# A change to a kernel

A Trainium2 kernel in Tile. Each change is traced through the code before it is run; then its result is given, and at the end why.

## The inputs

From the reference program:

~~~python
D_MODEL = 1024
BATCH = 1
SEQ = 2048
DEPTH = 2
N_MEM = 256
N_MIXERS = 2
N_A = (DEPTH + 1) // 2
N_B = DEPTH // 2
MIX_WIDTH = D_MODEL
MEM_HEADS = 4
MEM_HEAD_DIM = MIX_WIDTH // 4 // MEM_HEADS
MEM_WIDTH = MEM_HEADS * MEM_HEAD_DIM
MIXER_WIDTH = MIX_WIDTH - MEM_WIDTH
GLA_HEADS = 4
GLA_DV = MIXER_WIDTH // GLA_HEADS
GLA_DK = GLA_DV // 2
GLA_HK = GLA_HEADS * GLA_DK
GLA_GATE_RANK = 16
GLA_GATE_TAU = 16.0
GLA_CHUNK = 64
GLA_IN = 2 * GLA_HK + MIXER_WIDTH + GLA_GATE_RANK + MEM_WIDTH + MIX_WIDTH
DIL_GROUPS = ((128, 1), (512, 4), (2048, 16))
DIL_HEADS = 6
DIL_HEAD_DIM = MIXER_WIDTH // DIL_HEADS
DIL_IN = len(DIL_GROUPS) * 3 * MIXER_WIDTH + MEM_WIDTH + MIX_WIDTH
ROPE_THETA = 500000.0
ROPE_DIM = DIL_HEAD_DIM // 4
NORM_EPS = 1e-6
kernel_name = "hybrid_gla_dilated_memxattn"
_drawn_inputs = setup_inputs
def setup_inputs(seed: int = 0) -> dict:
    key = jax.random.key(seed)
    ks = jax.random.split(key, 16)
    f32 = jnp.float32
    nrm = lambda k, shape, scale: jax.random.normal(k, shape, f32) * scale
    return {
        "x": nrm(ks[0], (BATCH, SEQ, D_MODEL), 1.0),
        "mem": nrm(ks[1], (BATCH, N_MEM, D_MODEL), 1.0),
        "mem_norm_w": 1.0 + nrm(ks[2], (D_MODEL,), 0.02),
        "norm_w": 1.0 + nrm(ks[3], (DEPTH, D_MODEL), 0.02),
        "w_memkv": nrm(ks[4], (DEPTH, D_MODEL, 2 * MEM_WIDTH), D_MODEL ** -0.5),
        "w_out": nrm(ks[5], (DEPTH, MIX_WIDTH, D_MODEL), MIX_WIDTH ** -0.5),
        "w_in_a": nrm(ks[6], (N_A, D_MODEL, GLA_IN), D_MODEL ** -0.5),
        "w_gate_up": nrm(ks[7], (N_A, GLA_GATE_RANK, GLA_HK), GLA_GATE_RANK ** -0.5),
        "b_gate": nrm(ks[8], (N_A, GLA_HK), 0.1),
        "gla_norm_w": 1.0 + nrm(ks[9], (N_A, GLA_DV), 0.02),
        "w_in_b": nrm(ks[10], (N_B, D_MODEL, DIL_IN), D_MODEL ** -0.5),
        "final_norm_w": 1.0 + nrm(ks[11], (D_MODEL,), 0.02),
    }
def setup_inputs(seed=0):
    import zlib
    import numpy as np
    out = dict(_drawn_inputs(seed))
    spreads = {}
    factors = {'mem_norm_w': 8.0,
     'norm_w': 3.057,
     'b_gate': 2.872,
     'gla_norm_w': 5.984,
     'final_norm_w': 2.829}
    for name, (base, spread) in spreads.items():
        noise = np.random.default_rng([zlib.crc32(name.encode()), seed]).standard_normal(out[name].shape)
        drawn = base * np.exp(spread * noise) if base else spread * noise
        out[name] = __import__('jax').numpy.asarray(drawn.astype(out[name].dtype))
    for name, factor in factors.items():
        out[name] = (out[name] * factor).astype(out[name].dtype)
    return out
~~~

## The kernel

This version passes the check below. Parts that the changes do not touch are left out, as marked.

~~~python
import math
from contextlib import ExitStack
import concourse.bass as bass
import concourse.tile as tile
from concourse import mybir
F32 = mybir.dt.float32
F32R = mybir.dt.float32r
F16 = mybir.dt.float16
BF16 = mybir.dt.bfloat16
I32 = mybir.dt.int32
AF = mybir.ActivationFunctionType
ALU = mybir.AluOpType
AX = mybir.AxisListType
P = 128
T = 2048
D = 1024
KT = 8
NB = 16
EPS = 1e-6
HA = 4
DK = 96
DV = 192
NMEM = 256
SQ = 2.0 ** -16
SP = 2.0 ** 14
LSP = math.log(SP)
NEG = -3.0e38
GROUPS = ((1, 16), (4, 4), (16, 1))
SUMS_AT = (6, 8, 10, 12, 13, 14)
SWAP = [(i + 16) % 32 for i in range(32)]
def trunk(ctx, tc, a, out):
    nc = tc.nc
    PE, V, A, G, SY = nc.tensor, nc.vector, nc.scalar, nc.gpsimd, nc.sync
    uid = [0]
    def tl(pool, shape, dt, tag):
        uid[0] += 1
        return pool.tile(shape, dt, name=f"{tag}_{uid[0]}", tag=tag)
    def pool(name, bufs=1, side="left", space=None):
        kw = {"space": space} if space is not None else {"side": side}
        return tc.tile_pool(name=name, bufs=bufs, **kw)
    PS = bass.MemoryType.PSUM
    ps_mm = ctx.enter_context(pool("ps_mm", 2, space=PS))
    ps_tr = ctx.enter_context(pool("ps_tr", 2, space=PS))
    ps_g = ctx.enter_context(pool("ps_g", 2, space=PS))
    ps_o = ctx.enter_context(pool("ps_o", 1, space=PS))
# ... lines 46 to 48 left out
    sp = ctx.enter_context(pool("small", 4))
    stg = ctx.enter_context(pool("stg", 1))
    def bank(p_):
        return tl(p_, [P, 512], F32, p_.name)
    def cload(name, shape, dt=F32, src=None):
        t = tl(cp, shape, dt, name)
        SY.dma_start(t, a[name] if src is None else src)
        return t
# ... lines 57 to 64 left out
    def col(n=1):
        ncol[0] += n
        return cols[:, ncol[0] - n:ncol[0]]
# ... lines 68 to 75 left out
    def bcast_row(ap, n):
        return bass.AP(tensor=ap.tensor, offset=ap.offset, ap=[[0, P], [1, n]])
    def pow2(dst_s, dst_inv, src, lo, target):
        e = tl(sp, [P, 1], F32, "p2e")
        V.tensor_scalar(out=e, in0=src, scalar1=lo, scalar2=None, op0=ALU.max)
        V.tensor_scalar(out=e.bitcast(I32), in0=e.bitcast(I32), scalar1=0x7F800000,
                        scalar2=None, op0=ALU.bitwise_and)
        V.tensor_scalar(out=dst_inv, in0=e, scalar1=1.0 / target, scalar2=None, op0=ALU.mult)
        V.reciprocal(dst_s, dst_inv)
    def colsum(src):
        t = bank(ps_tr)
        PE.matmul(t[:, 0:1], ones, src, start=True, stop=True)
        return t[:, 0:1]
    def norm_scale(raw, junk, cps, dve_sq=False):
        rm = tl(sp, [P, 2], F32, "rm")
        for i in range(2):
# ... lines 92 to 108 left out
        return s, inv
    def load_w(wt, srcs, n, invh, staging, tag, cps, dve_sq=False):
        raw = tl(staging, [P, KT, n], F32, tag)
        for c0, ap in srcs:
# ... lines 113 to 125 left out
    def load_w256(ap, invh, wpool, spool=None, cps=None):
        wt = tl(wpool, [P, 2, KT, 256], F16, "w")
        return wt, load_w(wt, [(0, ap)], 256, invh, spool or stg, "stg", cps or ps_tr)
    def rstd_of(ss, n, dim):
        t = tl(sp, [P, n], F32, f"rs{n}")
        A.activation(out=t, in_=ss, func=AF.Ln, scale=1.0 / dim, bias=eps)
        A.activation(out=t, in_=t, func=AF.Exp, scale=-0.5)
        return t
    def rowss(x, junkp):
        j = tl(junkp, [P, D], BF16, "e")
        ss = tl(sp, [P, 1], F32, "ss")
        A.activation(out=j, in_=x, func=AF.Square, accum_out=ss)
        return ss
    def split_T(src, n, emit):
        for k0 in range(0, n, 4):
            k1 = min(k0 + 4, n)
            t = bank(ps_tr)
            for k in range(k0, k1):
                PE.transpose(t[:, (k - k0) * P:(k - k0 + 1) * P], src[:, k * P:(k + 1) * P], ident)
            emit(k0, k1, t[:, :(k1 - k0) * P])
    def split_P(src, n, hl, pt):
        fl = hl.rearrange("p a n -> p (a n)")
        hi, lo = fl[:, :n], fl[:, n:2 * n]
        A.activation(out=hi, in_=src, func=AF.Copy)
        G.tensor_tensor(out=lo, in0=src, in1=hi, op=ALU.subtract)
        SY.dma_start_transpose(pt[:, :2 * n // P, :], fl[:, :2 * n])
        pf = pt.rearrange("p a n -> p (a n)")
        return pf[:, :n], pf[:, n:2 * n]
    def mm3(o, sh, sl, mh, ml, first, last):
        PE.matmul(o, sh, mh, start=first, stop=False)
        PE.matmul(o, sh, ml, start=False, stop=False)
        PE.matmul(o, sl, mh, start=False, stop=last)
    def proj(o, hT, wt, c0, n):
        for k in range(KT):
            mm3(o, hT[:, 0, k, :], hT[:, 1, k, :], wt[:, 0, k, c0:c0 + n], wt[:, 1, k, c0:c0 + n],
                k == 0, k == KT - 1)
    def mem_kv(i, memT, spools):
# ... lines 163 to 186 left out
        return invs
    def load_mem(i, pl, invs, iq, flip=False):
        kk = tl(pl, [P, 4, 256], F16, f"kk{i}")
        kl = tl(pl, [P, 4, 256], F16, f"kl{i}")
# ... lines 191 to 202 left out
    def split_qm(t, wk):
        q2 = tl(wk, [P, 4, 2, 64], F16, "qm")
        tv = t.rearrange("p (h d) -> p h d", h=4)
        A.activation(out=q2[:, :, 0, :], in_=tv, func=AF.Copy, scale=SQ)
        V.scalar_tensor_tensor(out=q2[:, :, 1, :], in0=tv, scalar=SQ, in1=q2[:, :, 0, :], op0=ALU.mult,
                               op1=ALU.subtract)
        return q2
    def mem_T(q2, wk):
        qmT = tl(wk, [P, 512], F16, "qmT")
        t = tl(ps_tr, [P, 1024], F16, "ps_tr")
        for j in range(4):
            PE.transpose(t[:, j * P:(j + 1) * P], q2[:, j].rearrange("p a d -> p (a d)"), id16)
        V.tensor_copy(qmT, t[:, :512])
        return qmT
# ... lines 217 to 276 left out
    def neg_of(inv):
        t = col()
        V.tensor_scalar(out=t, in0=inv, scalar1=-1.0, scalar2=None, op0=ALU.mult)
        return t
# ... lines 281 to 294 left out
    br_d = [tl(dram, [P, 4, KT, P], F32, f"brd{c}") for c in range(4)]
# ... lines 296 to 299 left out
    cn = pa_ctx.enter_context(pool("cn", 1))
    def norm_w_scaled(i, p_, apply=True):
        nwb = tl(p_, [P, D], F32, f"nwb{i}")
        SY.dma_start(nwb, bcast_row(a["norm_w"][i], D))
# ... lines 304 to 314 left out
    with ExitStack() as c1:
        k1 = c1.enter_context(pool("k1", 2, "right"))
        k2 = c1.enter_context(pool("k2", 1, "right"))
        k0 = c1.enter_context(pool("k0", 1, "right"))
        w1 = c1.enter_context(pool("w1", 1, "right"))
        s1 = c1.enter_context(pool("s1", 1, "right"))
        def load_x(b):
            xt = tl(k1, [P, D], F32, "x")
            SY.dma_start(xt, x[b * P:(b + 1) * P, :])
            return xt
        def lw1(c0, n, spool, tag="stg"):
            wt = tl(w1, [P, 2, KT, n], F16, f"w1_{c0}")
            return wt, load_w(wt, [(0, w_in_a[:, c0:c0 + n])], n, invh0, spool, tag, ps_x, c0 != 1280)
# ... lines 328 to 336 left out
            def emit(k0, k1_, t):
                hi = hT[:, 0, k0:k1_, :].rearrange("p k n -> p (k n)")
                A.activation(out=hi, in_=t, func=AF.Copy, scale=sh0)
                V.scalar_tensor_tensor(out=hT[:, 1, k0:k1_, :].rearrange("p k n -> p (k n)"), in0=t,
                                       scalar=sh0, in1=hi, op0=ALU.mult, op1=ALU.subtract)
# ... lines 342 to 392 left out
        S = tl(k1, [DK, HA, DV], F32, "S")
# ... lines 394 to 437 left out
        def pre_b(hT, r):
            v = r[0]
            p1 = bank(ps_mm)
            proj(p1[:, 0:256], hT, wv0, 0, 256)
            A.activation(out=v[:, 0:256], in_=p1[:, 0:256], func=AF.Copy, scale=iv0)
            proj(p1[:, 256:512], hT, wv1, 0, 256)
            A.activation(out=v[:, 256:512], in_=p1[:, 256:512], func=AF.Copy, scale=iv1)
        def scaled(dst, ps, inv):
            V.scalar_tensor_tensor(out=dst, in0=ps, scalar=inv, in1=dst, op0=ALU.mult, op1=ALU.mult)
        def pre_c(hT, r):
            v, eb, enb, elb, dec = r
            p2 = bank(ps_mm)
            proj(p2[:, 0:256], hT, wk1, 0, 256)
            scaled(enb[:, 128:384], p2[:, 0:256], ik1)
            scaled(elb[:, 128:384], p2[:, 0:256], ik1)
        def pre_d(hT, r):
            v, eb, enb, elb, dec = r
            p3 = bank(ps_mm)
            proj(p3[:, 256:512], hT, wqk, 0, 256)
            scaled(enb[:, 0:128], p3[:, 384:512], iqk)
            scaled(elb[:, 0:128], p3[:, 384:512], iqk)
            scaled(eb[:, 256:384], p3[:, 256:384], iqs[:, 1:2])
            proj(p3[:, 0:256], hT, wq0, 0, 256)
            scaled(eb[:, 0:256], p3[:, 0:256], iqs[:, 0:1])
        def gla1(b, r):
# ... lines 463 to 465 left out
            def heads(t):
                return t.rearrange("p (h n) -> p h n", h=HA)
# ... lines 468 to 483 left out
            AT = ATs[b % 2]
# ... lines 485 to 525 left out
        for b in range(NB):
            S = gla2(b, pres[b][1], aqs[b], S)
# ... lines 528 to 549 left out
                    def emit(k0_, k1_, t, m=m):
                        V.tensor_copy(memT[:, k0_:k1_, m * P:(m + 1) * P], t.rearrange("p (k n) -> p k n", n=P))
# ... lines 552 to 559 left out
    with ExitStack() as c2:
        wo_p = c2.enter_context(pool("wo", 1, "right"))
        k1 = c2.enter_context(pool("a2k1", 2, "right"))
# ... lines 563 to 572 left out
        def a2_q(b):
            hT = tl(k1, [P, 2, KT, P], F16, "hT")
            SY.dma_start(hT, hT_d[b])
            pq = bank(ps_mm)
            proj(pq[:, :256], hT, wqm, 0, 256)
            qm = split_qm(pq[:, :256], k2)
            om = tl(k1, [P, 256], F32, "om")
            mem_pv(mem0, mem_scores(mem0, mem_T(qm, k2), k2, ("mp", "mpt"), mhs), om, ps_g)
            return hT, om
# ... lines 582 to 604 left out
            def emit(k0, k1_, t):
                hi = bT[:, 0, k0:k1_, :].rearrange("p k n -> p (k n)")
                A.activation(out=hi, in_=t, func=AF.Copy)
                V.tensor_tensor(out=bT[:, 1, k0:k1_, :].rearrange("p k n -> p (k n)"), in0=t, in1=hi,
                                op=ALU.subtract)
            split_T(sg, KT, emit)
            return bT
        def a2_out(b, bT, it):
# ... lines 613 to 625 left out
            return xt
        def a2_h2(b, xt):
            r = rstd_of(rowss(xt, k2), 1, D)
            xn = tl(k1, [P, D], F32, "sg")
            V.scalar_tensor_tensor(out=xn, in0=xt, scalar=r, in1=nw1, op0=ALU.mult, op1=ALU.mult)
            def emit(k0, k1_, t):
                tv = t.rearrange("p (k n) -> p k n", n=P)
                hi = h2T[:, 0, k0:k1_, b * P:(b + 1) * P]
                A.activation(out=hi, in_=tv, func=AF.Copy)
                V.tensor_tensor(out=h2T[:, 1, k0:k1_, b * P:(b + 1) * P], in0=tv, in1=hi, op=ALU.subtract)
# ... lines 636 to 646 left out
            def split(t, name, o, eng):
                o = o.rearrange("p a (k n) -> p a k n", k=4)
                A.activation(out=o[:, 0], in_=t, func=AF.Copy)
                eng.tensor_tensor(out=o[:, 1], in0=t, in1=o[:, 0], op=ALU.subtract)
                SY.dma_start(s_d[name][:, i], o)
# ... lines 652 to 677 left out
        xt = None
# ... lines 679 to 692 left out
    turn = [0]
    def mm_bank():
        turn[0] += 1
        return bank(ps_x if turn[0] % 3 == 0 else ps_mm)
    def perm(t, g):
        return t if g == 0 else t.rearrange("p (l f) -> p f l", f=GROUPS[g][0])
    def fold(t, g):
        return t if g == 0 else t.rearrange("p (f l) -> p f l", f=GROUPS[g][0])
    def gdst(t, g, c):
        if g == 0:
            return t[:, c * 512:(c + 1) * 512]
        f = GROUPS[g][0]
        n = 512 // f
        return t.rearrange("p (f l) -> p f l", f=f)[:, :, c * n:(c + 1) * n]
# ... lines 707 to 709 left out
    def wbase(u):
        return u[1] * 2304 + u[0] * 256
    def pair_raw(c0s):
        raw = tl(stg, [P, KT, 256], F32, "stg")
        for j, c0 in enumerate(c0s):
            v = w_in_b[:, c0:c0 + P].rearrange("(k p) n -> p k n", p=P)
            for k0 in (0, 4):
                SY.dma_start(raw[:, k0:k0 + 4, j * P:(j + 1) * P], v[:, k0:k0 + 4, :])
        return dict(raw=raw, w=[], m=len(c0s))
    def pair_norm(d, cps, common=False):
        raw = d["raw"]
        m = d["m"]
        d["w"] = [tl(wp, [P, 2, KT, P], F16, "w") for _ in range(m)]
        rm = tl(sp, [P, 2], F32, "rm")
        for j in range(m):
            A.activation(out=d["w"][j][:, 1].bitcast(BF16), in_=raw[:, :, j * P:(j + 1) * P], func=AF.Square,
                         accum_out=rm[:, j:j + 1])
        n = 1 if common else m
        rb = tl(sp, [P, n], BF16, f"rb{n}")
        if common:
            V.tensor_tensor(out=rb, in0=rm[:, 0:1], in1=rm[:, 1:2], op=ALU.add)
        else:
            V.tensor_copy(rb, rm[:, 0:n])
        tot = bank(cps)[:, 0:n]
        PE.matmul(tot, ones, rb, start=True, stop=True)
        s = tl(sp, [P, n], F32, f"ws{n}")
        A.activation(out=s, in_=tot, func=AF.Ln, bias=tiny)
        A.activation(out=s, in_=s, func=AF.Exp, scale=-0.5, bias=lscale)
# ... lines 738 to 744 left out
    def pair_split(d, j):
        w, r = d["w"][j], d["raw"][:, :, j * P:(j + 1) * P]
        A.activation(out=w[:, 0], in_=r, func=AF.Copy, scale=d["s"][j])
        V.scalar_tensor_tensor(out=w[:, 1], in0=r, scalar=d["s"][j], in1=w[:, 0], op0=ALU.mult, op1=ALU.subtract)
    def proj_t(w, c):
        t = mm_bank()
        cs = slice(c * 512, (c + 1) * 512)
        for k in range(KT):
            mm3(t, w[:, 0, k], w[:, 1, k], h2T[:, 0, k, cs], h2T[:, 1, k, cs], k == 0, k == KT - 1)
        return t
    heads = [((h // 2, g), h % 2) for h in range(6) for g in (2, 1, 0)]
    GATE2 = [7680, 7680 + P]
    def head_cols(n):
        if n == len(heads):
            return GATE2[1:]
        u, i = heads[n]
        return [wbase(u) + i * P, wbase(u) + 768 + i * P]
    with ExitStack() as cv:
# ... lines 763 to 769 left out
        H = T // 2
        Ss = {n: tl(svp, [P, 8, 2, 4, P], F16, n) for n in ("S1", "S2", "S4")}
        def c2(shape=(512,)):
            return tl(c2p, [P, *shape], F32, "c2")
        def quad(i, k, hl, x, n=1):
            t0 = x // 4 * 1024 + i * 512 + x % 4 * P
            return h2T[:, hl, 4 * k:4 * k + 4, t0:t0 + n * P]
        def f32q(i, k, x, eng):
            t = c2((4, P))
            eng.tensor_tensor(out=t, in0=quad(i, k, 0, x), in1=quad(i, k, 1, x), op=ALU.add)
            return t
        def split(t, hi, lo, eng):
            A.activation(out=hi, in_=t, func=AF.Copy)
            eng.tensor_tensor(out=lo, in0=t, in1=hi, op=ALU.subtract)
# ... lines 784 to 796 left out
        def load_s(xs):
            for n, t in Ss.items():
                SY.dma_start(t[:, xs], s_d[n][:, xs])
        def load_s3(x):
            for hl in range(2):
                SY.dma_start(quad(1, 0, hl, x), s_d["S3"][:, x, hl])
        COMBOS = ("B11", "T2", "T1", "T3", "B21", "T4", "B22")
        def set_raw(c0):
            raw = tl(stg, [P, KT, 256], F32, "stg")
            v = w_in_b[:, c0:c0 + 256].rearrange("(k p) n -> p k n", p=P)
            for k0 in (0, 4):
                SY.dma_start(raw[:, k0:k0 + 4, :], v[:, k0:k0 + 4, :])
            src = {f"B{r + 1}{q + 1}": raw[:, 4 * r:4 * r + 4, q * P:(q + 1) * P] for r in range(2) for q in range(2)}
            return dict(raw=raw, src=src, w={}, at=0)
        def set_norm(d, cps):
            d["t"] = tl(wp, [P, 2, 2, 4, P], F16, "w")
            j = d["t"][:, 0].rearrange("p a k n -> p (a k n)").bitcast(BF16).rearrange("p (k n) -> p k n", k=4)
            d["s"], d["inv"] = norm_scale(d["raw"], [j, j], cps)
            V.tensor_tensor(out=d["inv"], in0=d["inv"], in1=invh1, op=ALU.mult)
        def set_diff(d, n):
            x, y = {"T1": ("B12", "B11"), "T2": ("B22", "T1"), "T3": ("B22", "B12"), "T4": ("B21", "T2")}[n]
            d["src"][n] = c2((4, P))
            G.tensor_tensor(out=d["src"][n], in0=d["src"][x], in1=d["src"][y], op=ALU.subtract)
        def set_split(d):
            n = COMBOS[d["at"]]
            if d["at"] in (2, 4, 6):
                d["t"] = tl(wp, [P, 2, 2, 4, P], F16, "w")
            w = d["t"][:, d["at"] % 2]
            d["w"][n] = w
            d["at"] += 1
            A.activation(out=w[:, 0], in_=d["src"][n], func=AF.Copy, scale=d["s"])
            V.scalar_tensor_tensor(out=w[:, 1], in0=d["src"][n], scalar=d["s"], in1=w[:, 0], op0=ALU.mult,
                                   op1=ALU.subtract)
        def sblock(w, cc, sc, side, done):
            ops = {"A11": (0, 0), "A12": (0, 1), "A22": (1, 1), "S3": (1, 0)}
            def product(i, an):
                o = mm_bank()
                wt = w[COMBOS[i]]
                for k in range(4):
                    if an in ops:
                        mv, ov_ = [quad(*ops[an], x, cc * 4, 4)[:, k] for x in range(2)], o
                    else:
                        mv, ov_ = [Ss[an][:, cc * 4:cc * 4 + 4, x, k] for x in range(2)], o.rearrange(
                            "p (a n) -> p a n", a=4)
                    mm3(ov_, wt[:, 0, k], wt[:, 1, k], *mv, k == 0, k == 3)
                return o
            def added(out, ps, e):
                V.scalar_tensor_tensor(out=out, in0=ps, scalar=sc, in1=e, op0=ALU.mult, op1=ALU.add)
# ... lines 845 to 883 left out
        def out_gate(h, c, t):
            e = c2()
            V.tensor_scalar(out=e, in0=t, scalar1=-1.0, scalar2=87.0, op0=ALU.mult, op1=ALU.min)
            A.activation(out=e, in_=e, func=AF.Exp)
            A.activation(out=e, in_=e, func=AF.Ln, bias=one1)
            A.activation(out=e, in_=e, func=AF.Exp, scale=-1.0)
            V.tensor_tensor(out=t, in0=t, in1=e, op=ALU.mult)
            SY.dma_start(sg_d[h][:, c * 512:(c + 1) * 512], t)
        def out_q(c, pr, t):
            qv = tl(c2p, [P, 2, 512], F16, "c2")
            A.activation(out=qv[0:64, 0], in_=t[0:64], func=AF.Copy, scale=SQ)
            A.activation(out=qv[64:128, 1], in_=t[64:128], func=AF.Copy, scale=SQ)
            V.scalar_tensor_tensor(out=qv[64:128, 0], in0=t[0:64], scalar=SQ, in1=qv[0:64, 0],
                                   op0=ALU.mult, op1=ALU.subtract)
            V.scalar_tensor_tensor(out=qv[0:64, 1], in0=t[64:128], scalar=SQ, in1=qv[64:128, 1],
                                   op0=ALU.mult, op1=ALU.subtract)
            SY.dma_start(qm_d[c][:, 2 * pr:2 * pr + 2], qv)
        onats, qms, sds, msg = {}, {}, {}, {}
        def mem_q(p_):
            if p_ < NB:
                qms[p_] = tl(qk_, [P, 512], F16, "qmT")
                SY.dma_start(qms[p_].rearrange("p (j n) -> p j n", j=4),
                             qm_d[p_ // 4][:, :, (p_ % 4) * P:(p_ % 4 + 1) * P])
        def mem_a(p_):
            sds[p_] = mem_scores(mem1, qms.pop(p_), mk, ("mp", "mpt"), ((mk, "mh0"), (mk, "mh1")))
        def mem_b(p_):
            if p_ % 4 == 0:
                onats[p_ // 4] = [tl(mk, [P, 2, 256], F32, f"om{x}") for x in range(2)]
            mem_pv(mem1, sds.pop(p_), onats[p_ // 4][(p_ % 4) // 2][:, p_ % 2, :], ps_o)
        def mem_gate(c):
            msg[c] = [c2(), c2()]
            for pr in range(2):
                SY.dma_start(msg[c][pr], sg_d[6 + pr][:, c * 512:(c + 1) * 512])
        def mem_out(c):
            for pr in range(2):
                sg = msg[c][pr]
                t2 = bank(ps_tr)
                for p_ in range(4):
                    PE.transpose(t2[:, p_ * P:(p_ + 1) * P],
                                 onats[c][p_ // 2][:, p_ % 2, pr * P:(pr + 1) * P], ident)
                V.tensor_tensor(out=sg, in0=t2, in1=sg, op=ALU.mult)
                SY.dma_start(br_d[c][:, :, 6 + pr, :], sg.rearrange("p (n t) -> p n t", n=4))
        sets = [("v", (hp, g), wbase((hp, g)) + 1536) for hp in range(3) for g in (2, 1, 0)]
        sets.insert(1, ("g", 6, 7936))
        sets += [("g", 0, 7168), ("g", 2, 7424)]
        def gate4(c):
            t = proj_t(wg4["w"][0], c)
            e, sg = c2(), c2()
            V.tensor_scalar(out=e, in0=t, scalar1=gneg4, scalar2=87.0, op0=ALU.mult, op1=ALU.min)
            A.activation(out=e, in_=e, func=AF.Exp)
            A.activation(out=e, in_=e, func=AF.Ln, bias=one1)
            A.activation(out=e, in_=e, func=AF.Exp, scale=-1.0)
            V.scalar_tensor_tensor(out=sg, in0=t, scalar=wg4["inv"][0], in1=e, op0=ALU.mult, op1=ALU.mult)
            SY.dma_start(sg_d[4][:, c * 512:(c + 1) * 512], sg)
        def memq(c):
            for pr in range(2):
                out_q(c, pr, proj_t(wq["w"][pr], c))
        wq = pair_raw([6912, 7040])
        pair_norm(wq, ps_g, True)
        for j in range(2):
            pair_split(wq, j)
        mem1 = load_mem(1, mc, kvi[1], wq["inv"][0], True)
        wg4 = pair_raw([GATE2[0]])
        load_s(slice(0, 4))
        memq(1)
        out_q(3, 0, proj_t(wq["w"][0], 3))
        pair_norm(wg4, ps_g)
        pair_split(wg4, 0)
        gneg4 = neg_of(wg4["inv"][0])
# ... lines 953 to 957 left out
        gate4(3)
        load_s(slice(4, 6))
        for x in range(4, 6):
            load_s3(x)
        sums(6)
        memq(0)
        set_norm(cur, ps_g)
        for x in ("T1", "T2", "T3", "T4"):
            set_diff(cur, x)
# ... lines 967 to 976 left out
        after = None
        for n, (kind, key, c0) in enumerate(sets):
# ... lines 979 to 982 left out
            for cc in range(2):
                p_ = n * 2 + cc - 1
                def side(i):
                    if cc == 0 and i == 5:
                        (pair_norm if end else set_norm)(nxt, ps_tr)
                    if not end:
                        if cc == 0 and i in (5, 6):
                            set_diff(nxt, ("T1", "T2")[i - 5])
                        if cc == 1:
# ... lines 992 to 997 left out
                            if i == 4:
                                nx[0] = set_raw(sets[n + 2][2]) if n + 2 < len(sets) else pair_raw(head_cols(0))
                    elif cc == 1 and i < 2:
                        pair_split(nxt, i)
                    if end and cc == 1 and i == 1:
                        nx[0] = pair_raw(head_cols(1))
                    if i == 4:
                        if 0 <= p_ - 1 < NB:
                            mem_b(p_ - 1)
                            if p_ % 4 == 0:
                                mem_gate(p_ // 4 - 1)
                    if i == 5 and 0 <= p_ < NB:
                        mem_a(p_)
                        mem_q(p_ + 1)
                    if i == 1 and 1 < p_ < NB + 2 and p_ % 4 == 1:
                        mem_out(p_ // 4 - 1)
                nx = [None]
                def done(h, c, t):
                    if kind == "v":
                        out_v(key, h, c, t)
                    else:
                        out_gate(key + h, c, t)
# ... lines 1020 to 1030 left out
    masks = {"mw": mw, "mf": mw[:, P:2 * P]}
    rope = [tl(cb, [P, T // 2], F32, f"rope{x}") for x in range(2)]
    for x in range(2):
        for q in range(2):
            for y in range(2):
                SY.dma_start(rope[x][64 * q + 32 * y:64 * q + 32 * y + 32, :], a["rope"][64 * q + 32 * x:64 * q + 32 * x + 32, :])
    gk = c4.enter_context(pool("gk", 1))
    pk = c4.enter_context(pool("pk", 4))
    vp = c4.enter_context(pool("vp", 2))
    bk = c4.enter_context(pool("bk", 1))
    qp = c4.enter_context(pool("qp", 2))
    def load_v(n):
        u, i = heads[n]
        vt = tl(vp, [P, 4, 2, 4, P], F16, "v")
        SY.dma_start(vt, v_d[u[0], u[1], i])
        return vt
    def evac(ts, c, g, dsts, X):
        r0 = 64 * (c // 2)
        for j in range(2):
            A.activation(out=X[r0 + 32 * j:r0 + 32 * j + 32, :], in_=ts[j][0:32, :], func=AF.Copy)
        for j in range(2):
            hi = gdst(dsts[j][:, 0, :], g, c)
            A.activation(out=hi, in_=perm(ts[j], g), func=AF.Copy, scale=SQ)
            V.scalar_tensor_tensor(out=gdst(dsts[j][:, 1, :], g, c), in0=perm(ts[j], g), scalar=SQ, in1=hi,
                                   op0=ALU.mult, op1=ALU.subtract)
    def rope_quad(c, g, dsts, X):
        cs = slice(c * 512, (c + 1) * 512)
        W = tl(bk, [P, 512], F32, "rw")
        V.stream_shuffle(W, X, SWAP)
        G.tensor_tensor(out=W, in0=W, in1=rope[1][:, cs], op=ALU.mult)
        V.tensor_tensor(out=X, in0=X, in1=rope[0][:, cs], op=ALU.mult)
        V.tensor_tensor(out=W, in0=X, in1=W, op=ALU.add)
        hl = X.bitcast(F16).rearrange("p (a n) -> p a n", a=2)
# ... lines 1064 to 1066 left out
        for y in range(2):
            for j in range(2):
                r0 = 64 * y + 32 * j
                for x in range(2):
                    V.tensor_copy(gdst(dsts[j][0:32, x, :], g, c + 2 * y), fold(hl[r0:r0 + 32, x], g))
    def att_scores(hd, step):
        u = hd["u"]
        nph, nb = GROUPS[u[1]]
        q, k_ = hd["qk"]
        sc, nsc = hd["sc"], hd["nsc"]
        js = [step * 2, step * 2 + 1]
        ns = hd["ns"]
        if js[0] % ns == 0:
            hd["st"][js[0] // ns] = tl(sp, [P, 2 * ns], F32, f"st{ns}")
        st = hd["st"][js[0] // ns]
        jc = js[0] % ns
        s = bank(ps_g)
        mx = tl(sp, [P, 2], F32, "mx")
        pm = tl(pk, [P, 512], F32, "pm")
        ws = []
        at = 0
        slots = []
        for jj, j in enumerate(js):
            w = 2 if j % nb > 0 else 1
            ws.append(w)
            o = s[:, at:at + w * P]
            qs = slice(j * P, (j + 1) * P)
            ks = slice((j + 1 - w) * P, (j + 1) * P)
            mm3(o, q[:, 0, qs], q[:, 1, qs], k_[:, 0, ks], k_[:, 1, ks], True, True)
            slots += [(jj, hf, at // P + hf) for hf in range(w)]
            at += w * P
        at = 0
        for jj, w in enumerate(ws):
            V.tensor_tensor_reduce(out=pm[:, at:at + w * P], in0=s[:, at:at + w * P],
                                   in1=masks["mw" if w == 2 else "mf"], scale=1.0,
                                   scalar=NEG, op0=ALU.add, op1=ALU.max, accum_out=mx[:, jj:jj + 1])
            at += w * P
        V.tensor_scalar(out=st[:, jc:jc + 2], in0=mx, scalar1=nsc, scalar2=LSP, op0=ALU.mult, op1=ALU.add)
        at = 0
        for jj, j in enumerate(js):
            p_ = pm[:, at:at + ws[jj] * P]
            at += ws[jj] * P
            A.activation(out=p_, in_=p_, func=AF.Exp, scale=sc, bias=st[:, jc + jj:jc + jj + 1],
                         accum_out=st[:, ns + jc + jj:ns + jc + jj + 1])
        pth, ptl = split_P(pm[:, :at], at, tl(pk, [P, 2, 512], F16, "ph"), tl(pk, [P, 8, P], F16, "pt"))
        runs = []
        for jj, hf, sl in slots:
            kb = js[jj] - ws[jj] + 1 + hf
            if ws == [2, 2] and sl == 2:
                runs[-1][2] += 1
            else:
                runs.append([kb, sl, 1, js[jj] % 4])
        if len(runs) == 3 and ws == [2, 2]:
            runs = [runs[0], runs[2], runs[1]]
        hd["pv"][step] = (pth, ptl, runs)
    def att_pv(hd, step):
        u, vt = hd["u"], hd["v"]
        pth, ptl, runs = hd["pv"].pop(step)
        j2 = step % 2
        if j2 == 0:
            hd["ob"] = bank(ps_o)
        ob = hd["ob"]
        for r_, (kb, sl, n, j) in enumerate(runs):
            x, y = (kb // 4, kb % 4) if u[1] == 0 else (kb % 4, kb // 4)
            cs = slice(sl * P, (sl + n) * P)
            mm3(ob[:, j * P:(j + n) * P], vt[:, x, 0, y], vt[:, x, 1, y], pth[:, cs], ptl[:, cs],
                j2 == 0 and r_ == 0, j2 == 1 and r_ == len(runs) - 1)
        if j2 == 1:
            j4 = step // 2
            osb = tl(*((bk, [P, 512], F32, "rw") if hd["ns"] < 16 and j4 % 2 else (gk, [P, 512], F32, "osb")))
            V.tensor_copy(osb, ob)
            if hd["ns"] == 16:
                SY.dma_start(o_d[hd["h"]][u[1]][:, j4 * 512:(j4 + 1) * 512], osb)
            else:
                hd["osb"][j4] = osb
    def att_stats(hd, x):
        u, h, ns = hd["u"], hd["h"], hd["ns"]
        g = u[1]
        nph, nb = GROUPS[g]
        t = bank(ps_tr)
        PE.transpose(t[:2 * ns, :P], hd["st"][x], ident)
        stT = tl(gk, [32, P], F32, "stT")[0:2 * ns, :]
        n = 16 // nph
        V.tensor_copy(stT.rearrange("p (r l) -> p r l", r=n), t[:2 * ns, :P].rearrange("p (l r) -> p r l", r=n))
        for s_ in range(2):
            rows = stT[s_ * ns:(s_ + 1) * ns, :].rearrange("p (r l) -> p r l", r=n)
            dv = st_d[h][s_, g, :].rearrange("(r f b l) -> f b r l", r=n, f=nph, b=nb)
            if g == 0:
                SY.dma_start(dv[0][x * ns:(x + 1) * ns], rows)
            elif g == 1:
                for p_ in range(nph):
                    SY.dma_start(dv[p_], rows[p_ * 4:(p_ + 1) * 4])
            else:
                SY.dma_start(st_d[h][s_, g, :].rearrange("(q l) -> q l", q=16), stT[s_ * 16:(s_ + 1) * 16, :])
    def prep_load(h, c=None):
        n = P if c is None else 32
        l0 = 0 if c is None else 32 * c
        nm = tl(gk, [16, 3, P], F32, "nm")[:, :, 0:n]
        dn = tl(gk, [16, 3, P], F32, "dn")[:, :, 0:n]
        for s_, t in ((0, nm), (1, dn)):
            SY.dma_start(t, st_d[h][s_].rearrange("g (q l) -> q g l", q=16)[:, :, l0:l0 + n])
        return h, c, n, nm, dn
    def prep_mix(d):
        h, c, n, nm, dn = d
        mn = tl(gk, [16, P], F32, "mn")[:, 0:n]
        V.tensor_tensor(out=mn, in0=nm[:, 0, :], in1=nm[:, 1, :], op=ALU.min)
        V.tensor_tensor(out=mn, in0=mn, in1=nm[:, 2, :], op=ALU.min)
        for g in range(3):
            V.tensor_tensor(out=nm[:, g, :], in0=mn, in1=nm[:, g, :], op=ALU.subtract)
        A.activation(out=nm, in_=nm, func=AF.Exp)
        V.tensor_tensor(out=dn, in0=dn, in1=nm, op=ALU.mult)
        V.tensor_tensor(out=mn, in0=dn[:, 0, :], in1=dn[:, 1, :], op=ALU.add)
        V.tensor_tensor(out=mn, in0=mn, in1=dn[:, 2, :], op=ALU.add)
        V.reciprocal(mn, mn)
        for g in range(3):
            V.scalar_tensor_tensor(out=nm[:, g, :], in0=nm[:, g, :], scalar=fsc[h // 2, g][0:16, :], in1=mn,
                                   op0=ALU.mult, op1=ALU.mult)
        fv = f_d[h].rearrange("c g (q l) -> g q c l", q=16)
        for g in range(3):
            if c is None:
                SY.dma_start(fv[g], nm[:, g, :].rearrange("q (c l) -> q c l", c=4))
            else:
                SY.dma_start(fv[g][:, c], nm[:, g, :])
    def item_og(h, c, osb=None):
        cs = slice(c * 512, (c + 1) * 512)
        sg = tl(bk, [P, 512], F32, "sg")
        SY.dma_start(sg, sg_d[h][:, cs])
        og = tl(gk, [P, 3, 512], F32, "og")
        if h < 5:
            SY.dma_start(og[:, 0, :], o_d[h][0][:, cs])
        SY.dma_start(og[:, 1, :].rearrange("p (f l) -> p f l", f=4), gdst(o_d[h][1], 1, c))
        SY.dma_start(og[:, 2, :].rearrange("p (f l) -> p f l", f=16), gdst(o_d[h][2], 2, c))
        return h, c, sg, og
    def item_fb(h, c):
        fb = tl(gk, [P, 3, 16, 32], F32, "fb")
        src = f_d[h][c, 0, :]
        SY.dma_start(fb.rearrange("p g q l -> p (g q l)"),
                     bass.AP(tensor=src.tensor, offset=src.offset, ap=[[0, P], [1, 1536]]))
        return fb
    def item_mix(it, fb, osb=None):
        h, c, sg, og = it
        o0 = og[:, 0, :] if osb is None else osb
        G.tensor_tensor(out=fb[:, 2], in0=og[:, 2, :].rearrange("p (q l) -> p q l", q=16),
                        in1=fb[:, 2], op=ALU.mult)
        V.tensor_tensor(out=fb[:, 0], in0=o0.rearrange("p (l q) -> p q l", q=16),
                        in1=fb[:, 0], op=ALU.mult)
        f1v = fb[:, 1].rearrange("p (r f) l -> p r f l", f=4)
        G.tensor_tensor(out=f1v, in0=og[:, 1, :].rearrange("p (f l r) -> p r f l", f=4, r=4),
                        in1=f1v, op=ALU.mult)
        acc = fb[:, 0]
        V.tensor_tensor(out=acc, in0=acc, in1=fb[:, 2], op=ALU.add)
        V.tensor_tensor(out=acc, in0=acc, in1=fb[:, 1], op=ALU.add)
        sv = sg.rearrange("p (l q) -> p q l", q=16)
        V.tensor_tensor(out=sv, in0=acc, in1=sv, op=ALU.mult)
        if osb is None:
            SY.dma_start(br_d[c][:, :, h, :], sg.rearrange("p (n t) -> p n t", n=4))
        return sg
    NH = len(heads)
    NS = 8 * NH
    hds, live = {}, {}
    wcur, wnext = cur, nxt
    def gate_silu(t, c):
        sg = tl(bk, [P, 512], F32, "sg2")
        silu(t, 512, [wg5["inv"][0]], [gneg5], sg, bk, "rx")
        SY.dma_start(sg_d[5][:, c * 512:(c + 1) * 512], sg)
    def scores(at):
        att_scores(hds[at // 8], at % 8)
    def pv(at):
        att_pv(hds[at // 8], at % 8)
        if at % 8 == 7 and at // 8 % 3 < 2:
            att_stats(hds.pop(at // 8), 0)
    preps, items = {}, {}
    for s in range(NS):
        n, e = divmod(s, 8)
        if s >= 10:
            scores(s - 10)
# ... lines 1243 to 1245 left out
        if e == 0:
            d = wcur
            sc = col()
            V.tensor_scalar(out=sc, in0=d["inv"][0], scalar1=d["inv"][1],
                            scalar2=(128.0 ** -0.5) / (SQ * SQ), op0=ALU.mult, op1=ALU.mult)
            hds[n] = dict(u=u, h=u[0] * 2 + i, sc=sc, nsc=neg_of(sc), pv={}, st={}, osb={},
                          ns=16 if n + 1 < NH else 4, qk=[tl(qp, [P, 2, T], F16, nm) for nm in ("q", "k")])
            if n > 0:
                wnext = pair_raw(head_cols(n + 1))
        c = (0, 2, 1, 3)[e // 2]
        live[e % 2] = proj_t(d["w"][e % 2], c)
        if e % 4 == 0:
            rx = tl(bk, [P, 512], F32, "rx")
        if e % 2 == 1:
            evac([live[0], live[1]], c, u[1], hds[n]["qk"], rx)
            wcur = wnext
        if e % 4 == 3:
            rope_quad(c % 2, u[1], hds[n]["qk"], rx)
        if e == 2:
            pair_norm(wcur, ps_tr)
        elif 4 <= e < 4 + wcur["m"]:
            pair_split(wcur, e - 4)
        if e == 6:
            hds[n]["v"] = load_v(n)
        h, x = divmod(s - 35, 24)
        if 0 <= h < 5:
            step = 4 if h < 4 else 2
            if x == 0:
                att_stats(hds[3 * h + 2], 0)
                preps[h] = prep_load(h)
            if x == 1:
                prep_mix(preps.pop(h))
            y, z = divmod(x - 5, step)
            if 0 <= y < 4 and z == 0:
                item_mix(*items.pop(y))
            y, z = divmod(x - 3, step)
            if 0 <= y < 4 and z == 0:
                items[y] = (item_og(h, y), item_fb(h, y))
    WSH = [P, 4, 256]
    def wo_raw(j, t):
        SY.dma_start(t, a["w_out"][1, :, j * 256:(j + 1) * 256].rearrange("(k p) n -> p k n", p=P))
        return t
    def wo_split(raw, hi, lo):
        A.activation(out=hi, in_=raw, func=AF.Copy)
        V.tensor_tensor(out=lo, in0=raw, in1=hi.bitcast(F32), op=ALU.subtract)
    last = hds[NH - 1]
    wg5 = wcur
    gneg5 = neg_of(wg5["inv"][0])
    gt = {}
    def gate_half(x):
        c, hf = divmod(x, 2)
        if hf == 0:
            gt[c] = mm_bank()
        w = wg5["w"][0]
        cs = slice(c * 512, (c + 1) * 512)
        for k in range(4 * hf, 4 * hf + 4):
            mm3(gt[c], w[:, 0, k], w[:, 1, k], h2T[:, 0, k, cs], h2T[:, 1, k, cs], k == 0, k == KT - 1)
        if hf == 1:
            gate_silu(gt.pop(c), c)
    raws = {0: wo_raw(0, tl(stg, [P, KT, 256], F32, "stg"))}
    wo0 = [tl(wp, WSH, F32R, "w") for _ in range(4)]
    its, fbs, pre, b5s = {}, {}, {}, {}
    for x in range(14):
        if x < 10:
            scores(NS - 10 + x)
        if x < 13:
            pv(NS - 13 + x)
        c, odd = divmod(x - 4, 2)
        if 0 <= c < 4 and not odd:
            att_stats(last, c)
        if x < 8:
            gate_half(x)
        if 0 <= c < 4:
            if not odd:
                pre[c] = prep_load(5, c)
                its[c] = item_og(5, c)
            else:
                prep_mix(pre.pop(c))
                fbs[c] = item_fb(5, c)
        c, odd = divmod(x - 6, 2)
        if 0 <= c < 4 and not odd:
            sg = item_mix(its.pop(c), fbs.pop(c), last["osb"].pop(c))
            b5s[c] = tl(vp, [P, 2, 512], F32R, "v")
            wo_split(sg, b5s[c][:, 0], b5s[c][:, 1])
        if x in (1, 2):
            kh = x - 1
            wo_split(raws[0][:, 4 * kh:4 * kh + 4], wo0[kh], wo0[2 + kh])
        if x == 2:
            raws[1] = wo_raw(1, tl(stg, [P, KT, 256], F32, "stg"))
            wo1 = [tl(qp, [P, KT, 256], F32R, nm) for nm in ("q", "k")]
        if x in (5, 6):
            ks = slice(4 * (x - 5), 4 * (x - 4))
            wo_split(raws[1][:, ks], wo1[0][:, ks], wo1[1][:, ks])
        if x == 5:
            raws[2] = wo_raw(2, tl(vp, [P, KT, 256], F32, "v"))
        if x == 6:
            raws[3] = wo_raw(3, tl(stg, [P, KT, 256], F32, "stg"))
        if x == 7:
            ch.close()
            f0 = c4.enter_context(pool("f0", 1, "right"))
            fp = c4.enter_context(pool("fp", 3, "right"))
            wo2 = [tl(f0, [P, KT, 512], F32R, nm) for nm in ("wh2", "wl2")]
            x1v = x1_d.rearrange("(b p) d -> b p d", p=P)
            ov = out.rearrange("(b p) d -> b p d", p=P)
            fw = tl(wp, [P, D], F32, "w")
            SY.dma_start(fw, bcast_row(a["final_norm_w"], D))
            def load_b(p_):
                xt = tl(fp, [P, D], F32, "x")
                br = tl(f0, [P, KT - 1, P], F32, "br")
                for k0, k1 in ((0, 5), (6, 8)):
                    o = 0 if k0 == 0 else 5
                    SY.dma_start(br[:, o:o + k1 - k0], br_d[p_ // 4][:, p_ % 4, k0:k1])
                SY.dma_start(xt, x1v[p_])
                bhl = tl(f0, [P, 2, KT - 1, P], F32R, ("bhl0", "bhl1")[p_ % 2])
                wo_split(br, bhl[:, 0], bhl[:, 1])
                return dict(p=p_, x=xt, b=bhl, ss=tl(sp, [P, 4], F32, "ss4"), n=0, t={},
                            e=tl(pk, [P, D], BF16, "pm"))
            def wcol(k, lo, c0, n):
                if c0 < 256:
                    return wo0[2 * lo + k // 4][:, k % 4, c0:c0 + n]
                if c0 < 512:
                    return wo1[lo][:, k, c0 - 256:c0 - 256 + n]
                return wo2[lo][:, k, c0 - 512:c0 - 512 + n]
            def f_main(d, parts):
                t = mm_bank()
                d["t"][parts[0]] = t
                lo_ = parts[0][0]
                for c0, n in parts:
                    for k in range(KT - 1):
                        w = k if k < 5 else k + 1
                        mm3(t[:, c0 - lo_:c0 - lo_ + n], d["b"][:, 0, k], d["b"][:, 1, k], wcol(w, 0, c0, n),
                            wcol(w, 1, c0, n), k == 0 and c0 == lo_, False)
            def f_fin(d, parts):
                t = d["t"].pop(parts[0])
                lo_, hi_ = parts[0][0], parts[-1][0] + parts[-1][1]
                b5 = b5s[d["p"] // 4]
                ts = slice(d["p"] % 4 * P, (d["p"] % 4 + 1) * P)
                for c0, n in parts:
                    mm3(t[:, c0 - lo_:c0 - lo_ + n], b5[:, 0, ts], b5[:, 1, ts], wcol(5, 0, c0, n), wcol(5, 1, c0, n),
                        False, c0 + n == hi_)
                cs = slice(lo_, hi_)
                V.tensor_tensor(out=d["x"][:, cs], in0=t[:, :hi_ - lo_], in1=d["x"][:, cs], op=ALU.add)
                A.activation(out=d["e"][:, cs], in_=d["x"][:, cs], func=AF.Square,
                             accum_out=d["ss"][:, d["n"]:d["n"] + 1])
                d["n"] += 1
            def f_mm(d, parts):
                f_main(d, parts)
                f_fin(d, parts)
            def f_end(p_, d, w):
                tot = tl(sp, [P, 1], F32, "ss")
                V.tensor_reduce(out=tot, in_=d["ss"][:, :d["n"]], axis=AX.X, op=ALU.add)
                r = rstd_of(tot, 1, D)
                xt = d["x"]
                for c0 in range(0, D, w):
                    cs = slice(c0, c0 + w)
                    V.scalar_tensor_tensor(out=xt[:, cs], in0=xt[:, cs], scalar=r, in1=fw[:, cs], op0=ALU.mult,
                                           op1=ALU.mult)
                    SY.dma_start(ov[p_][:, cs], xt[:, cs])
            P1, P2 = [(0, 256), (256, 256)], [(512, 512)]
            fs = {}
        if x in (8, 9):
            fs[x - 8] = load_b(x - 8)
        if x in (9, 10, 11, 12):
            j, kh = divmod(x - 9, 2)
            ks = slice(4 * kh, 4 * kh + 4)
            wo_split(raws[2 + j][:, ks], *(w[:, ks, j * 256:(j + 1) * 256] for w in wo2))
        if x == 9:
            f_main(fs[0], P1)
        if x == 10:
            f_main(fs[1], P1)
        if x == 12:
            f_main(fs[0], P2)
            fs[2] = load_b(2)
    for p_ in range(NB):
        d = fs.pop(p_)
        if p_ > 1:
            f_mm(d, P1)
        if p_ + 1 < NB and p_ > 1:
            fs[p_ + 1] = load_b(p_ + 1)
        if p_ == 0:
            f_fin(d, P1)
            f_fin(d, P2)
        elif p_ == 1:
            f_fin(d, P1)
            f_mm(d, P2)
        elif p_ + 1 < NB:
            f_mm(d, P2)
        else:
            f_mm(d, [(512, 256)])
            f_mm(d, [(768, 256)])
        f_end(p_, d, D if p_ + 1 < NB else 512)
def _constants():
    import numpy as np
    f = np.float32
    c = {}
    c["ident"] = np.eye(P, dtype=f)
    i = np.arange(P)
    c["tri"] = (((i[:, None] >= 64) & (i[:, None] <= i[None, :])).astype(f)
                - ((i[:, None] < 64) & (i[:, None] > i[None, :])).astype(f)) / f(16)
    c["rev"] = (i[:, None] > i[None, :]).astype(f) / f(16)
    c["ind"] = ((i[:, None] // 64) <= np.arange(2)[None, :]).astype(f) / f(16)
    c["cmask"] = (i[:, None] <= i[None, :]).astype(np.int32)
    half = 16
    inv = f(500000.0) ** (-np.arange(half, dtype=f) / f(half))
    tok = np.arange(T)
    ang = tok.astype(f)[None, :] * inv[:, None]
    co, si = np.cos(ang), np.sin(ang)
    tab = np.concatenate([co, co, -si, si], axis=0)
    c["rope"] = np.concatenate([tab[:, :T // 2], tab[:, T // 2:]], axis=0).astype(f)
    def mask(qt, kt):
        d = qt[:, None] - kt[None, :]
        return np.where((d >= 0) & (d <= P), f(0), f(NEG)).astype(f)
    c["mf"] = mask(i, i)
    c["mw"] = mask(i + P, np.arange(256))
    return c
_INS = {
    "x": (T, D), "mem": (NMEM, D), "mem_norm_w": (D,), "norm_w": (2, D), "w_memkv": (2, D, 512),
    "w_out": (2, D, D), "w_in_a": (D, 2832), "w_gate_up": (16, 384), "b_gate": (1, 384),
    "gla_norm_w": (1, DV), "w_in_b": (D, 8192), "final_norm_w": (D,),
}
def kernel(**inputs):
    import numpy as np
    import concourse.bacc as bacc
    from concourse.bass_utils import run_bass_kernel_spmd
    nc = bacc.Bacc("TRN2", target_bir_lowering=False, num_devices=1)
    arrays, aps = {}, {}
    data = {n: np.ascontiguousarray(np.asarray(inputs[n])).reshape(s) for n, s in _INS.items()}
    data.update(_constants())
    for n, v in data.items():
        arrays[f"in_{n}"] = v
        aps[n] = nc.dram_tensor(f"in_{n}", v.shape, mybir.dt.from_np(v.dtype), kind="ExternalInput").ap()
    out = nc.dram_tensor("out_0", (T, D), F32, kind="ExternalOutput").ap()
    with tile.TileContext(nc, schedule_with_timeline_sim=True) as tc, ExitStack() as ctx:
        trunk(ctx, tc, aps, out)
    r = run_bass_kernel_spmd(nc, [arrays], core_ids=[0])
    return r.results[0]["out_0"].reshape(1, T, D)
~~~

## The check

Each version is built for the chip and then run in the instruction-level simulator with its race detector on. The run must end, and the outputs must be finite and agree with the reference within bounds. A version can fail by a data race, a semaphore race, a deadlock, NaN or inf, wrong values, a read of memory that it has not written, or a refusal by the build. The simulator fills memory that was never written with NaN and refuses most reads of bytes that still belong to an earlier tile. Tile gives a tile its slot at its first write; tiles of one tag take their slots in the order in which the code first writes them, while other ready work may be reordered; a deadlock over slots is found when the kernel is built.

## Change 1, to the kernel above

~~~diff
--- before.py
+++ after.py
@@ -1124,7 +1124,7 @@
         pth, ptl, runs = hd["pv"].pop(step)
         j2 = step % 2
         if j2 == 0:
-            hd["ob"] = bank(ps_o)
+            hd["ob"] = bank((ps_o, ps_tr)[step // 2 % 2])
         ob = hd["ob"]
         for r_, (kb, sl, n, j) in enumerate(runs):
             x, y = (kb // 4, kb % 4) if u[1] == 0 else (kb % 4, kb // 4)
@@ -1275,10 +1275,10 @@
                 preps[h] = prep_load(h)
             if x == 1:
                 prep_mix(preps.pop(h))
-            y, z = divmod(x - 5, step)
+            y, z = divmod(x - 3 - step, step)
             if 0 <= y < 4 and z == 0:
                 item_mix(*items.pop(y))
-            y, z = divmod(x - 3, step)
+            y, z = divmod(x - 1 - step, step)
             if 0 <= y < 4 and z == 0:
                 items[y] = (item_og(h, y), item_fb(h, y))
     WSH = [P, 4, 256]
@@ -1302,6 +1302,10 @@
             mm3(gt[c], w[:, 0, k], w[:, 1, k], h2T[:, 0, k, cs], h2T[:, 1, k, cs], k == 0, k == KT - 1)
         if hf == 1:
             gate_silu(gt.pop(c), c)
+    def load_br(p_):
+        for k0, k1 in ((0, 5), (6, 8)):
+            o = 0 if k0 == 0 else 5
+            SY.dma_start(brs[p_ % 2][:, o:o + k1 - k0], br_d[p_ // 4][:, p_ % 4, k0:k1])
     raws = {0: wo_raw(0, tl(stg, [P, KT, 256], F32, "stg"))}
     wo0 = [tl(wp, WSH, F32R, "w") for _ in range(4)]
     its, fbs, pre, b5s = {}, {}, {}, {}
@@ -1310,11 +1314,20 @@
             scores(NS - 10 + x)
         if x < 13:
             pv(NS - 13 + x)
-        c, odd = divmod(x - 4, 2)
+        if x == 7:
+            f_main(fs[0], P1)
+        if x == 9:
+            f_main(fs[1], P1)
+        for y in ((0, 1), (2, 3), (4,), (5,), (6,), (7,))[x] if x < 6 else ():
+            gate_half(y)
+        c, odd = divmod(x - 3, 2)
         if 0 <= c < 4 and not odd:
             att_stats(last, c)
-        if x < 8:
-            gate_half(x)
+        c, odd = divmod(x - 4, 2)
+        if x == 1:
+            brs = [t[:, 0:(KT - 1) * P].rearrange("p (k n) -> p k n", k=KT - 1) for t in rope]
+            for y in range(2):
+                load_br(y)
         if 0 <= c < 4:
             if not odd:
                 pre[c] = prep_load(5, c)
@@ -1333,14 +1346,14 @@
         if x == 2:
             raws[1] = wo_raw(1, tl(stg, [P, KT, 256], F32, "stg"))
             wo1 = [tl(qp, [P, KT, 256], F32R, nm) for nm in ("q", "k")]
-        if x in (5, 6):
-            ks = slice(4 * (x - 5), 4 * (x - 4))
+        if x in (4, 5):
+            ks = slice(4 * (x - 4), 4 * (x - 3))
             wo_split(raws[1][:, ks], wo1[0][:, ks], wo1[1][:, ks])
-        if x == 5:
+        if x == 4:
             raws[2] = wo_raw(2, tl(vp, [P, KT, 256], F32, "v"))
         if x == 6:
             raws[3] = wo_raw(3, tl(stg, [P, KT, 256], F32, "stg"))
-        if x == 7:
+        if x == 5:
             ch.close()
             f0 = c4.enter_context(pool("f0", 1, "right"))
             fp = c4.enter_context(pool("fp", 3, "right"))
@@ -1349,16 +1362,14 @@
             ov = out.rearrange("(b p) d -> b p d", p=P)
             fw = tl(wp, [P, D], F32, "w")
             SY.dma_start(fw, bcast_row(a["final_norm_w"], D))
-            def load_b(p_):
+            bhls = [tl(f0, [P, 2, KT - 1, P], F32R, f"bhl{y}") for y in range(2)]
+            def load_b(p_, br=True):
+                if br:
+                    load_br(p_)
                 xt = tl(fp, [P, D], F32, "x")
-                br = tl(f0, [P, KT - 1, P], F32, "br")
-                for k0, k1 in ((0, 5), (6, 8)):
-                    o = 0 if k0 == 0 else 5
-                    SY.dma_start(br[:, o:o + k1 - k0], br_d[p_ // 4][:, p_ % 4, k0:k1])
                 SY.dma_start(xt, x1v[p_])
-                bhl = tl(f0, [P, 2, KT - 1, P], F32R, ("bhl0", "bhl1")[p_ % 2])
-                wo_split(br, bhl[:, 0], bhl[:, 1])
-                return dict(p=p_, x=xt, b=bhl, ss=tl(sp, [P, 4], F32, "ss4"), n=0, t={},
+                wo_split(brs[p_ % 2], bhls[p_ % 3][:, 0], bhls[p_ % 3][:, 1])
+                return dict(p=p_, x=xt, b=bhls[p_ % 3], ss=tl(sp, [P, 4], F32, "ss4"), n=0, t={},
                             e=tl(pk, [P, D], BF16, "pm"))
             def wcol(k, lo, c0, n):
                 if c0 < 256:
@@ -1366,8 +1377,8 @@
                 if c0 < 512:
                     return wo1[lo][:, k, c0 - 256:c0 - 256 + n]
                 return wo2[lo][:, k, c0 - 512:c0 - 512 + n]
-            def f_main(d, parts):
-                t = mm_bank()
+            def f_main(d, parts, t=None):
+                t = mm_bank() if t is None else t
                 d["t"][parts[0]] = t
                 lo_ = parts[0][0]
                 for c0, n in parts:
@@ -1403,37 +1414,35 @@
                     SY.dma_start(ov[p_][:, cs], xt[:, cs])
             P1, P2 = [(0, 256), (256, 256)], [(512, 512)]
             fs = {}
-        if x in (8, 9):
-            fs[x - 8] = load_b(x - 8)
-        if x in (9, 10, 11, 12):
-            j, kh = divmod(x - 9, 2)
+        if x in (6, 7):
+            fs[x - 6] = load_b(x - 6, False)
+        if x in (7, 8, 9, 10):
+            j, kh = divmod(x - 7, 2)
             ks = slice(4 * kh, 4 * kh + 4)
             wo_split(raws[2 + j][:, ks], *(w[:, ks, j * 256:(j + 1) * 256] for w in wo2))
-        if x == 9:
-            f_main(fs[0], P1)
         if x == 10:
-            f_main(fs[1], P1)
-        if x == 12:
-            f_main(fs[0], P2)
+            bhls.append(tl(qp, [P, 2, KT - 1, P], F32R, "q"))
             fs[2] = load_b(2)
+        if x in (11, 12):
+            f_main(fs[x - 11], P2, bank(ps_g))
+        if x == 13:
+            f_main(fs[2], P1)
     for p_ in range(NB):
         d = fs.pop(p_)
-        if p_ > 1:
+        if p_ < 3:
+            f_fin(d, P1)
+        else:
             f_mm(d, P1)
-        if p_ + 1 < NB and p_ > 1:
-            fs[p_ + 1] = load_b(p_ + 1)
-        if p_ == 0:
-            f_fin(d, P1)
+        if p_ < 2:
             f_fin(d, P2)
-        elif p_ == 1:
-            f_fin(d, P1)
-            f_mm(d, P2)
         elif p_ + 1 < NB:
             f_mm(d, P2)
         else:
             f_mm(d, [(512, 256)])
             f_mm(d, [(768, 256)])
         f_end(p_, d, D if p_ + 1 < NB else 512)
+        if p_ + 3 < NB:
+            fs[p_ + 3] = load_b(p_ + 3)
 def _constants():
     import numpy as np
     f = np.float32
~~~

### Trace

1. The diff, hunk by hunk.
- `att_pv`: accumulator `ob` comes from `ps_o` or `ps_tr` by `step // 2 % 2`.
- Main head loop: `item_mix` and `item_og`/`item_fb` move to `x - 3 - step` and `x - 1 - step`.
- `load_br` is new and fills `brs[p_ % 2]` from `br_d`.
- Tail loop: `f_main` for blocks 0 and 1 moves to x=7 and 9, gates are packed into x=0..5, `att_stats(last, c)` moves to x=3,5,7,9, and `brs` views the two `rope` tiles.
- `raws[1]` splits move to x=4,5, `raws[2]` to x=4, and `ch.close()` to x=5.
- `load_b` loses tag `br`; `bhls` holds two tiles in `f0` and one in `qp` tag `q`, indexed `p_ % 3`.
- `f_main` takes an optional bank; two P2 halves use `ps_g`. The final loop loads three blocks ahead.

2. Banks of `ob`. Steps 0,1 use `ps_o`, 2,3 `ps_tr`, 4,5 `ps_o`, 6,7 `ps_tr`. `ps_tr` has two slots. While one `ob` is open, `pair_norm(wcur, ps_tr)` or `att_stats` needs the other and releases it after its own read. Could two `ob` tiles fill both? The one of steps 2,3 ends at `V.tensor_copy(osb, ob)`. For the last head that copy goes to tag `rw`, last used by `rope_quad` at s=143, so it proceeds. Each slot is a whole bank, so the start flag on `j2 == 0 and r_ == 0` clears no neighbour's bits; the Trainium skill's PSUM page gives the region as that 2 KiB bank by quadrants written.

3. Main loop timing. For h<4, step=4: og at x=5,9,13,17 and mix at x=7,11,15,19, all below 24. For h=4, step=2: og at 3,5,7,9 and mix at 5,7,9,11; s=131+x ends at x=12. Each `items.pop(y)` follows its store, and at x=5 with step 2 mix(0) precedes og(1), so the single `og` and `fb` slots turn over. `prep_mix` at x=1 has written `f_d`. Closed.

4. Gates. x=0 runs halves 0,1; x=1 runs 2,3; x=2..5 run 4,5,6,7. `gate_silu` for c therefore finishes at x=0,1,3,5, while `item_og(5, c)` reads `sg_d[5]` at x=4,6,8,10. Does `ch.close()` at x=5 cut off `h2T`? `gate_half(7)` is written earlier in the same trip, so its reads come before the close. The opening of `ch` is left out.

5. Statistics. At x the score call is step x-2 of head 17. `st[c]` needs steps 2c and 2c+1, hence x=2c+3, exactly the new call, after `scores` in that trip. `prep_load(5, c)` follows at x=2c+4. It also needs head 16's statistics: `pv(135)` runs at x=4 and calls `att_stats` before `prep_load(5, 0)`. Ordered.

6. `brs` over `rope`. Each tile is [128,1024] F32; the view uses 7*128=896 columns. The last `rope` read is at s=143, and `load_br(0)` and `load_br(1)` are written at x=1, so this is a tracked write after read. Are the bytes in `br_d[0]` ready? Head 4, c=0 is stored at s=136, memory heads 6,7 earlier, and index 5 is skipped by `((0, 5), (6, 8))`. Slices 0:5 and 5:7 fill all seven planes before `wo_split` at x=6 and 7. Load 2 overwrites `brs[0]` after split 0 at x=6; load 3 overwrites `brs[1]` after split 1 at x=7; later load p+3 follows split p+1, emitted at least two trips before.

7. Weights. `raws[0]` is split at x=1,2, then `raws[1]` enters `stg` at x=2 and is split at x=4,5 (k 0:4, 4:8). `raws[3]` enters `stg` at x=6. `raws[2]` takes a `vp` slot at x=4: `pv(135)`, the last reader of head 16's `v`, stands earlier in that trip. Splits at x=7,8 fill `wo2` columns 0:256 and at x=9,10 256:512. P1 uses only `wo0` and `wo1`, complete by x=5, and its first use is x=7. P2 begins at x=11.

8. Tag `q`, two slots. Head 16's q is last read by `scores(135)` at x=1, and `wo1[0]` is first written at x=4. Head 17's q is last read by `scores(143)` at x=9, and the third `bhls` tile is written at x=10. Its 2*7*128*4=7168 bytes fit the 8192-byte slot. `load_b(2)` comes after the append, so index 2 exists.

9. PSUM holds at the end. `f_main` for blocks 0,1,2 makes three consecutive `mm_bank` calls (x=7,9,13); with no gate between, they fall on one `ps_x` and two `ps_mm` banks. Two P2 halves hold both `ps_g` banks from x=11,12, after the last scores at x=9. What still must run before `f_fin`? Attention PV uses `ps_o`/`ps_tr`, and statistics use `ps_tr`; neither wants a held bank. Block 0 then releases its bank before block 2's P2 asks for one.

10. `vp` and `sg` as a deadlock question. `b5s[0]` takes the slot of `raws[2]`, freed by the x=7,8 splits, or that of head 17's `v`. That `v` is freed after the x=12 matmuls, whose `ob` sits in `ps_tr` and can start because the steps 2,3 `ob` was copied. The last `ob` copy to `rw` awaits `item_mix` 1, which needs `sg` released by `wo_split` of block group 0, hence only `b5s[0]`. `b5s[2]` awaits the end of p=3, which uses `b5s[0]` alone; `b5s[3]` awaits p=7. The chain runs one way.

11. Final loop. p=0,1 finish P1 and P2; p=2 finishes P1 and runs P2; p=3.. run both. The keys `(0, 256)` and `(512, 512)` match the pops. Loads for p+3 come after `f_end(p)`: `fp` has three slots for x, and `bhls[(p+3) % 3]` was last read by block p's matmuls. The last load is 15, at p=12. `e` and `ss4` are first written in `f_fin`, so early creation holds no slot. `f0` loses 3584 bytes of `br`, so space shrinks.

12. Operand legality. The `bhls` tiles are F32R written by the scalar and vector engines in `wo_split`, as `mm3` reads them. `ob` in `ps_tr` is read by VectorE only, and GpSimd never touches it.

13. Weighing. No step leads to a failure. The riskiest access is the third `bhls` tile over head 17's q, closed by `if x == 10` after `scores(NS - 10 + x)` ends at x=9. Next is the pair of held `ps_tr` accumulators, closed by the copy into `rw`. Remaining doubt lies in unseen pool openings and slot interplay. The forecast is a pass.

Verdict before the run: it passes the check (chance of passing: 85 in 100).

### Result

The version passed the check. It also gave the right result on a Trainium2 chip.

## Why change 1 passed

A near version produced NaN or inf:

~~~text
NonfiniteError: brd3_107_195 has 16384 nan elements, 20%
~~~

From that version to this one:

~~~diff
--- before.py
+++ after.py
@@ -1276,8 +1276,8 @@
             if x == 1:
                 prep_mix(preps.pop(h))
-            y, z = divmod(x - 7, step)
+            y, z = divmod(x - 3 - step, step)
             if 0 <= y < 4 and z == 0:
                 item_mix(*items.pop(y))
-            y, z = divmod(x - 5, step)
+            y, z = divmod(x - 1 - step, step)
             if 0 <= y < 4 and z == 0:
                 items[y] = (item_og(h, y), item_fb(h, y))
@@ -1315,10 +1315,14 @@
         if x < 13:
             pv(NS - 13 + x)
-        c, odd = divmod(x - 4, 2)
+        if x == 7:
+            f_main(fs[0], P1)
+        if x == 9:
+            f_main(fs[1], P1)
+        for y in ((0, 1), (2, 3), (4,), (5,), (6,), (7,))[x] if x < 6 else ():
+            gate_half(y)
+        c, odd = divmod(x - 3, 2)
         if 0 <= c < 4 and not odd:
             att_stats(last, c)
-        if x < 4:
-            gate_half(2 * x)
-            gate_half(2 * x + 1)
+        c, odd = divmod(x - 4, 2)
         if x == 1:
             brs = [t[:, 0:(KT - 1) * P].rearrange("p (k n) -> p k n", k=KT - 1) for t in rope]
@@ -1350,5 +1354,5 @@
         if x == 6:
             raws[3] = wo_raw(3, tl(stg, [P, KT, 256], F32, "stg"))
-        if x == 4:
+        if x == 5:
             ch.close()
             f0 = c4.enter_context(pool("f0", 1, "right"))
@@ -1411,14 +1415,10 @@
             P1, P2 = [(0, 256), (256, 256)], [(512, 512)]
             fs = {}
-        if x in (5, 6):
-            fs[x - 5] = load_b(x - 5, False)
+        if x in (6, 7):
+            fs[x - 6] = load_b(x - 6, False)
         if x in (7, 8, 9, 10):
             j, kh = divmod(x - 7, 2)
             ks = slice(4 * kh, 4 * kh + 4)
             wo_split(raws[2 + j][:, ks], *(w[:, ks, j * 256:(j + 1) * 256] for w in wo2))
-        if x == 7:
-            f_main(fs[0], P1)
-        if x == 8:
-            f_main(fs[1], P1)
         if x == 10:
             bhls.append(tl(qp, [P, 2, KT - 1, P], F32R, "q"))
~~~

The schedule could most easily have broken in the main head loop, where each item must finish before `for s in range(NS)` ends. With `NS = 144` and `divmod(s - 35, 24)`, head 4 sees only x=0 to 12, with `step` equal to 2. The passing line `divmod(x - 3 - step, step)` mixes y=0..3 at x=5,7,9,11, so all four run.

The near version had `divmod(x - 7, step)`, which asks for x=7,9,11,13. x=13 would be s=144, which does not exist, so `item_mix` for head 4, c=3 was never emitted. Its store, `br_d[c][:, :, h, :]`, never filled plane 4 of `br_d[3]`.

The message fits. A load of planes 0:5 of one block holds 128*5*128 = 81920 elements, and one missing plane is 128*128 = 16384, exactly 20%. The named tensor is `brd3`. For heads 0 to 3, `step` is 4 and both forms give x=7,11,15,19. The rule comes from the code's loop bounds and the check's NaN fill. The other differing lines move the `item_og`/`item_fb` loads or tail work and do not remove this store.

The trace in hindsight. The forecast was right. Step 3 decided it: it ran head 4 with step 2, gave mixes at 5,7,9,11 and set the end at x=12, which is the point where the near version lost its last store. Step 6 checked only the c=0 store in `br_d[0]`; the c=3 store rests on step 3. The pass settles the doubts over slots and held banks left open in steps 9, 10 and 13 for this build. Steps 4 and 9 touch openings of `ch` and `ps_x` that are left out. Step 13 ranked the third `bhls` tile as riskiest, while the known near failure lay in the loop offset.

To carry over. When work is delayed inside a software-pipelined loop with a variable step, compute the last trip of every item, with its own step, against the loop's end, and confirm that each slice read later still has its store.
